# A change to a kernel

A Trainium2 kernel in raw Bass. Each change is traced through the code before it is run; then its result is given, and at the end why.

## The inputs

From the reference program:

~~~python
D_MODEL = 1024
BATCH = 1
SEQ = 1024
DEPTH = 2
DEC_BATCH = 8
DEC_SEQ = 16
PAST_LEN = 128
CHUNK = 64
N_MIXERS = 2
N_A = (DEPTH + 1) // 2
N_B = DEPTH // 2
H_A = 4
DK = D_MODEL // (2 * H_A)
DV = D_MODEL // H_A
QK_W = H_A * DK
V_W = H_A * DV
A_PROJ = 2 * QK_W + 2 * V_W + 2 * H_A
GATE_CAP = 15.0
F_BIAS = 3.0
MLP_CHUNK = 128
G_B = 4
MLP_INNER = 2 * D_MODEL
DG = MLP_INNER // G_B
D_FF = -(-8 * D_MODEL // (3 * 256)) * 256
EPS = 1e-6
kernel_name = 'hybrid_mlstm_chunkmlp_stream_step'
_drawn_inputs = setup_inputs
def setup_inputs(seed: int = 0) -> dict:
    key = jax.random.key(seed)
    ks = jax.random.split(key, 24)
    f32 = jnp.float32
    nrm = lambda k, s, sc: jax.random.normal(k, s, f32) * sc
    a_b_gate = jnp.concatenate([
        nrm(ks[8], (N_A, H_A), 0.1),
        F_BIAS + nrm(ks[9], (N_A, H_A), 0.5)], axis=-1)
    return {
        'x_prompt': nrm(ks[0], (BATCH, SEQ, D_MODEL), 1.0),
        'x_sample': nrm(ks[1], (DEC_BATCH, DEC_SEQ, D_MODEL), 1.0),
        'state_C': nrm(ks[2], (DEC_BATCH, N_A, H_A, DV, DK), 0.1),
        'state_n': nrm(ks[3], (DEC_BATCH, N_A, H_A, DK), 0.5),
        'state_m': nrm(ks[4], (DEC_BATCH, N_A, H_A), 0.5),
        'g_mix': 1.0 + nrm(ks[5], (DEPTH, D_MODEL), 0.02),
        'g_ffn': 1.0 + nrm(ks[6], (DEPTH, D_MODEL), 0.02),
        'g_final': 1.0 + nrm(ks[7], (D_MODEL,), 0.02),
        'a_w_in': nrm(ks[10], (N_A, D_MODEL, A_PROJ), D_MODEL ** -0.5),
        'a_b_gate': a_b_gate,
        'a_g_out': 1.0 + nrm(ks[11], (N_A, V_W), 0.02),
        'a_w_out': nrm(ks[12], (N_A, V_W, D_MODEL), V_W ** -0.5),
        'b_w_in': nrm(ks[13], (N_B, D_MODEL, 2 * MLP_INNER), D_MODEL ** -0.5),
        'b_g_v': 1.0 + nrm(ks[14], (N_B, MLP_INNER), 0.02),
        'b_w_s': nrm(ks[15], (N_B, G_B, MLP_CHUNK, MLP_CHUNK), MLP_CHUNK ** -0.5),
        'b_b_s': 1.0 + nrm(ks[16], (N_B, G_B, MLP_CHUNK), 0.02),
        'b_w_out': nrm(ks[17], (N_B, MLP_INNER, D_MODEL), MLP_INNER ** -0.5),
        'f_w_gu': nrm(ks[18], (DEPTH, D_MODEL, 2 * D_FF), D_MODEL ** -0.5),
        'f_w_down': nrm(ks[19], (DEPTH, D_FF, D_MODEL), D_FF ** -0.5),
    }
def setup_inputs(seed=0):
    import zlib
    import numpy as np
    out = dict(_drawn_inputs(seed))
    spreads = {}
    factors = {'g_ffn': 2.974, 'g_final': 2.865, 'a_g_out': 4.658, 'b_g_v': 2.786, 'b_b_s': 5.418}
    for name, (base, spread) in spreads.items():
        noise = np.random.default_rng([zlib.crc32(name.encode()), seed]).standard_normal(out[name].shape)
        drawn = base * np.exp(spread * noise) if base else spread * noise
        out[name] = __import__('jax').numpy.asarray(drawn.astype(out[name].dtype))
    for name, factor in factors.items():
        out[name] = (out[name] * factor).astype(out[name].dtype)
    return out
~~~

## The kernel

This version passes the check below. Parts that the changes do not touch are left out, as marked.

~~~python
from contextlib import ExitStack
import concourse.bass as bass
import concourse.mybir as mybir
from concourse.alu_op_type import AluOpType as ALU
ACT = mybir.ActivationFunctionType
F32 = mybir.dt.float32
F32R = mybir.dt.float32r
P = 128
D = 1024
KD = D // P
SEQ = 1024
DEC_B, DEC_S = 8, 16
NT = (SEQ + DEC_B * DEC_S) // P
NP = SEQ // P
TOK = NT * P
NG = 3
TG = TOK // NG
TPG = NT // NG
H, DK, DV = 4, 128, 256
QK_W, V_W = H * DK, H * DV
A_PROJ = 2 * QK_W + 2 * V_W + 2 * H
CAP = 15.0
# ... lines 23 to 27 left out
EPS = 1e-6
# ... lines 29 to 32 left out
Q_A, Q_M, Q_WI, Q_EMT, Q_WS, Q_DECAY, NQ = 0, 1, 2, 3, 4, 5, 6
# ... lines 34 to 39 left out
    def count(self, i, u, add=0):
# ... lines 41 to 93 left out
def u_pieces(i):
    return (U_PIECES_LAST, U_FREES_LAST) if type(i) is int and i == NF // 4 - 1 else (U_PIECES, U_FREES)
def splits_after(n):
    done = sum(v for k, v in SPLITS_AFTER.items() if k < n)
    return P_ORDER[done:done + SPLITS_AFTER.get(n, 0)]
LAST_K = KD - 1
PLAIN_NORMS = [0, 2]
def hi_done(n, g, k):
    return KD * NG * PLAIN_NORMS.index(n) + BY_GROUP.index((g, k)) + 1
def lo_done(n, g, k):
# ... lines 104 to 111 stand in the diff
def taken(t):
    mine = TICKETS[t] in BY_ACT
    return sum((x in BY_ACT) == mine for x in TICKETS[:t + 1])
NTICK = len(TICKETS)
N_ACT = sum(x in BY_ACT for x in TICKETS)
N_DVE = NTICK - N_ACT
def build(nc, x_prompt, x_sample, state_C, state_n, state_m, g_mix, g_ffn, g_final,
# ... lines 119 to 122 left out
    with ctx:
        def sb(name, shape, dt=F32, stack=ctx):
            return stack.enter_context(nc.sbuf_tensor(name, shape, dt))
        def sem(name):
            return ctx.enter_context(nc.semaphore(name))
# ... lines 128 to 131 left out
        ident = sb("ident", [P, P])
        ones = sb("ones", [P, P])
        gains = sb("gains", [P, G_ALL])
        r_tok = gains[:, 0:NT]
        tri = sb("tri", [P, P])
        tri_s = sb("tri_s", [P, P])
        eps_t = sb("eps_t", [P, 1])
# ... lines 139 to 176 left out
        with ExitStack() as part:
# ... lines 178 to 180 left out
            qT = pa("qT", [P, TOK])
            v_tok = pa("v_tok", [P, NT, DV + 1])
            sig_o = pa("sig_o", [P, 2, TOK])
            dmat = pa("dmat", [P, NT, P])
            qw = pa("qw", [P, TOK])
# ... lines 186 to 191 left out
            num = pa("num", [P, NT, DV + 1])
            c_nat = pa("c_nat", [P, 2, DEC_B, DK])
            with ExitStack() as sub:
                state = sb("state", [P, NT, DV + 1], F32, sub)
                c_smp = sb("c_smp", [P, DEC_B, DV + 1], F32, sub)
            with ExitStack() as sub:
                h_hi = sb("h_hi", [P, 2, TOK], F32R, sub)
            hold_h = pa("hold_h", [P, (NT + DEC_B) * (DV + 1)])
            pack = pa("pack", [P, H, NQ, NT])
            cur = pa("cur", [P, NQ, NT])
# ... lines 202 to 204 left out
            b_mem = pa("b_mem", [P, DEC_B])
            n_nat = pa("n_nat", [DEC_B, DK])
            g_bias = pa("g_bias", [2 * H, 1])
            g_h = pa("g_h", [P, 2])
            nstat = pa("nstat", [P, 6, NT])
# ... lines 210 to 217 stand in the diff
        q_blk = kT[:, 0:DEC_B * P].rearrange("p (b t) -> p b t", b=DEC_B)
        h_tail = hold_h[:, (NT + DEC_B) * (DV + 1) - 4 * P:(NT + DEC_B) * (DV + 1)]
        blk, blk_last, last = (h_tail[:, k * P:(k + 1) * P] for k in range(3))
        reset = h_tail[0:H * NT, 3 * P:4 * P]
        small = num_flat[:, 0:8 * H * NT].rearrange("p (q h c) -> p q h c", q=8, h=H)
        gtok = num_flat[:, 8 * H * NT:8 * H * NT + NT * 2 * H].rearrange("p (c g) -> p c g", c=NT)
        gT = qT
        aT = qw
        h_f = dmat[:, :, :].rearrange("p c t -> p (c t)")
        with ExitStack() as part:
            vs = sb("vs", [P, NT, NF, P], F32, part)
        with ExitStack() as part:
# ... lines 230 to 242 left out
            with ExitStack() as sub:
                rstd_b = sb("rstd_b", [P, TOK], F32, sub)
        t_tail = t_b[:, :, :].rearrange("p a t -> p (a t)")[:, G_B * P:2 * TG]
        first_block = t_tail[:, 0:G_B * DEC_S].rearrange("p (g s) -> p g s", g=G_B)
        mv = t_tail[:, 64:64 + 2 * NT].rearrange("p (c s) -> p c s", c=NT)
# ... lines 248 to 253 stand in the diff
            return ps[b % 8][:, 0:n]
        const_ok = sem("const_ok")
        x_loaded = [sem(f"x_loaded{g}") for g in range(NG)]
        rows_loaded = sem("rows_loaded")
        small_loaded = sem("small_loaded")
# ... lines 259 to 277 left out
        dve_step = sem("dve_step")
        act_step = sem("act_step")
        pool_step = sem("pool_step")
        gt_mm, gt_act, gt_scaled, gt_tr, gate_pe, gate_dve, gate_act = (
            sem(x) for x in ("gt_mm", "gt_act", "gt_scaled", "gt_tr", "gate_pe", "gate_dve", "gate_act"))
# ... lines 283 to 290 stand in the diff
        stored = sem("stored")
        g_scaled = [sem(f"g_scaled{x}") for x in range(2)]
        s_scaled = [sem(f"s_scaled{x}") for x in range(2)]
        g_silu = [sem(f"g_silu{x}") for x in range(2)]
        h_full = [sem(f"h_full{x}") for x in range(2)]
# ... lines 296 to 314 left out
        def tok(t, g):
            return t[..., g * TG:(g + 1) * TG]
        def tiles(ap):
            return ap.rearrange("p (c t) -> p c t", c=TPG)
# ... lines 319 to 332 left out
        def _(sp):
            def load(phase, i, u, src, width=P):
# ... lines 335 to 341 left out
                sp.dma_start(dst, src).then_inc(raw_loaded[r], 16)
            a_in = a_w_in[0].rearrange("(k p) n -> p k n", p=P)
            for g in range(NG):
                for c in range(TPG * g, TPG * g + TPG):
                    src = x_prompt[0, c * P:(c + 1) * P, :] if c < NP else x_sample.rearrange("b s d -> (b s) d")
                    sp.dma_start(x_in[:, c, :], src).then_inc(x_loaded[g], 16)
                if g == 0:
                    for at, src, n in ((G_MIX, g_mix.rearrange("l (k p) -> (l k) p", p=P), 2 * KD),
# ... lines 350 to 353 left out
                        sp.dma_start(gain_rows[at:at + n, :], src).then_inc(rows_loaded, 16)
                    sp.wait_ge(raw_clear, 1)
                    load(W_GATES, 0, 0, a_in[:, :, A_PROJ - 2 * H:A_PROJ], 2 * H)
            sp.dma_start(m_in[:, :], state_m[:, 0, :].unsqueeze(1).to_broadcast([DEC_B, DEC_S, H]))\
# ... lines 358 to 362 left out
            n_in = state_n[:, 0].rearrange("b h d -> h b d")
            n_to = n_sample[:, 0].rearrange("b h d -> h b d")
            def head(h):
                def load_vo(u):
                    at = 2 * QK_W + (u % 2) * P + (V_W if u >= 4 else 0)
# ... lines 368 to 377 stand in the diff
                    sp.wait_ge(c_stored, h * (16 * 5) + 1)
                for j in range(2):
                    sp.dma_start(c_nat[:, j, :, :], c_in[bass.ds(h, 1), j].rearrange("o v b d -> (o v) b d"))\
                        .then_inc(c_loaded, 16)
                sp.dma_start(n_nat[:, :], n_in[bass.ds(h, 1)].rearrange("o b d -> (o b) d")).then_inc(n_loaded, 16)
                load_vo(4)
                load_vo(5)
                for u in range(6, 8):
                    load(W_HEADS, h, u, a_out[bass.ds(h * 2 + (u - 6), 1)].rearrange("o p n -> (o p) n"))
                sp.wait_ge(t_act, h * N_ACT + taken(ticket("cfin")))
                sp.dma_start(C_prompt[0, 0].rearrange("h (j v) d -> h v j d", j=2)[bass.ds(h, 1)]
                             .rearrange("o v j d -> (o v) j d"), c_out[:, 0:2, :]).then_inc(c_stored, 16)
                sp.dma_start(n_prompt[0, 0].rearrange("h (d o) -> h d o", o=1)[bass.ds(h, 1)]
                             .rearrange("a d o -> (a d) o"), c_out[:, 2, 0:1]).then_inc(c_stored, 16)
                sp.wait_ge(t_dve, h * N_DVE + taken(ticket("un")))
# ... lines 393 to 395 left out
                sp.dma_start(n_to[bass.ds(h, 1)].rearrange("o b d -> (o b) d"), n_nat[:, :]).then_inc(c_stored, 16)
# ... lines 397 to 399 left out
            def ffn(layer, before):
# ... lines 401 to 405 left out
                def load_down(i, c):
                    sp.dma_start(w_raw[c][:, :, :].rearrange("p k n -> p (k n)"),
                                 down[bass.ds(step(i, 2, c), 1)].rearrange("o p n -> (o p) n")).then_inc(f_loaded[c], 16)
# ... lines 409 to 470 left out
            sp.dma_start(rstd_b[:, :], rstd_kept.to_broadcast([P, TOK])).then_inc(b_rstd_back, 16)
# ... lines 472 to 487 left out
        def _(pool):
# ... lines 489 to 531 left out
            def split_unit(phase, i, u, slot_free=None):
# ... lines 533 to 542 left out
                nc.gpsimd.tensor_tensor(w_lo[s][:, :, :], w_raw[r][:, :, :], w_hi[s][:, :, :].bitcast(F32),
                                        ALU.subtract).then_inc(split, 1)
# ... lines 545 to 548 left out
            def ffn(layer):
                def lower(i, pos, src):
                    pool.wait_ge(left_hi, prepared(layer, i, pos))
                    nc.gpsimd.tensor_tensor(left(layer, w_lo, pos), src, left(layer, w_hi, pos).bitcast(F32),
                                            ALU.subtract).then_inc(left_lo, 1)
# ... lines 554 to 604 left out
        def _(pe):
# ... lines 606 to 631 left out
            def row_sums(n, b=6):
                for c in range(NT):
                    pe.wait_ge(summed, NG * n + c // TPG + 1)
# ... lines 635 to 638 left out
            for c in range(NT):
# ... lines 640 to 643 left out
                if c % TPG == 0:
                    pe.wait_ge(x_loaded[c // TPG], 16 * TPG)
# ... lines 646 to 670 left out
            def gates_sums():
                pe.wait_ge(gate_dve, 1)
# ... lines 673 to 675 left out
                ins.then_inc(gate_pe, 1)
            def gates_max():
                pe.wait_ge(gate_dve, 2)
                pe.transpose(ps[6][0:H * NT, 0:P], small[:, 2, :, :].rearrange("p h c -> p (h c)"), ident[:, :])\
                    .then_inc(gate_pe, 1)
                pe.wait_ge(gate_dve, 3)
                pe.transpose(ps[6][:, P:P + H * NT], aT[0:H * NT, P:2 * P], ident[0:H * NT, 0:H * NT])\
                    .then_inc(gate_pe, 1)
            def gates_last():
                pe.wait_ge(gate_dve, 4)
                for c0, c1, m in ((0, NP, last), (NP, NT, blk_last)):
                    ins = pe.matmul(by_head(6, 2 * P)[:, :, c0:c1], m[:, :], cm[:, :, c0:c1], start=True, stop=True)
                ins.then_inc(gate_pe, 1)
            def gates_decay():
                pe.wait_ge(gate_dve, 5)
# ... lines 691 to 697 stand in the diff
                elif n == 1:
                    sum_all(0, 1, 4)
                    sum_all(0, 2, 4)
                elif n == 2:
                    pe.wait_ge(r_ready, NG)
# ... lines 703 to 710 left out
            def head(h):
                first = type(h) is int
                def turn(n):
                    if n < 3:
                        pe.wait_ge(a_evac, h * 6 + 3 + n + 1)
                        src = tok(kT[:, :], n)
                    else:
                        pe.wait_ge(a_vtmp, h * 6 + (n - 3) + 1)
                        src = v_tmp[:, (n % 2) * TG:(n % 2 + 1) * TG]
# ... lines 720 to 746 left out
                def wait_bank(t):
                    if t >= 8:
                        if TICKETS[t - 8] in BY_ACT:
                            pe.wait_ge(t_act, h * N_ACT + taken(t - 8))
                        else:
                            pe.wait_ge(t_dve, h * N_DVE + taken(t - 8))
                    elif t < 3:
                        pe.wait_ge(a_sig, h * 3 + t + 1)
                    elif t < 6:
# ... lines 756 to 768 stand in the diff
                    for c in range(g * TPG, (g + 1) * TPG):
                        ins = pe.matmul(bank(t)[:, (c % TPG) * P:(c % TPG + 1) * P], kT[:, c * P:(c + 1) * P],
                                        qT[:, c * P:(c + 1) * P], start=True, stop=True)
                    ins.then_inc(t_pe, 1)
                pe.wait_ge(c_loaded, h * 32 + 32)
                pe.wait_ge(n_loaded, h * 16 + 16)
                wait_bank(ticket("nt"))
                for k in range(4):
                    t = ticket("ctr", k)
                    wait_bank(t)
                    for b in range(2):
                        for j in range(2):
                            ins = pe.transpose(ps[t % 8][:, (2 * b + j) * P:(2 * b + j + 1) * P],
                                               c_nat[:, j, 2 * k + b, :], ident[:, :])
                    ins.then_inc(t_pe, 1)
                t = ticket("nt")
                pe.transpose(ps[t % 8][:, 0:DEC_B], n_nat[:, :], ident[0:DEC_B, 0:DEC_B]).then_inc(t_pe, 1)
                for c in range(NP):
                    t = ticket("u", c)
                    wait_bank(t)
                    pe.matmul(bank(t, DV + 1), k_tok[:, c, :], v_tok[:, c, :], start=True, stop=True)\
                        .then_inc(t_pe, 1)
                pe.wait_ge(a_kb, h + 1)
                for j in range(2):
                    for half in range(2):
                        t = ticket("us", 2 * j + half)
                        wait_bank(t)
                        pe.matmul(ps[t % 8][:, :], v_tok[:, NP, j * P:(j + 1) * P],
                                  k_blk[:, 4 * half:4 * half + 4, :], start=True, stop=True).then_inc(t_pe, 1)
                t = ticket("un")
                wait_bank(t)
                pe.matmul(ps[t % 8][0:DEC_B, 0:DK], b_mem[:, :], k_tok[:, NP, :], start=True, stop=True)\
                    .then_inc(t_pe, 1)
                t = ticket("cfin")
                wait_bank(t)
                pe.wait_ge(t_dve, h * N_DVE + taken(ticket("u", NP - 1)))
                for j in range(2):
                    ins = pe.transpose(ps[t % 8][:, j * P:(j + 1) * P], state[:, NP, j * P:(j + 1) * P], ident[:, :])
                ins.then_inc(t_pe, 1)
                for c in range(NT):
                    t = ticket("pv", c)
                    wait_bank(t)
                    if c == NP:
                        pe.wait_ge(a_qblk, h + 1)
                    pe.matmul(bank(t, DV + 1), dmat[:, c, :], v_tok[:, c, :], start=True, stop=False)
                    if c < NP:
                        ins = pe.matmul(bank(t, DV + 1), qw[:, c * P:(c + 1) * P], state[:, c, :],
                                        start=False, stop=True)
                    else:
                        for b in range(DEC_B):
                            ins = pe.matmul(bank(t, DV + 1), q_blk[:, b, :], c_smp[:, b, :],
                                            start=False, stop=(b == DEC_B - 1))
                    ins.then_inc(t_pe, 1)
                pe.wait_ge(split, W_HEADS.count(h, 5, 1))
                def o_piece(g):
                    t = ticket("o", g)
# ... lines 825 to 831 stand in the diff
                        for c in range(TPG):
                            ins = pe.transpose(bank(t)[:, c * P:(c + 1) * P],
                                               num[:, g * TPG + c, j * P:(j + 1) * P], ident[:, :])
                        ins.then_inc(t_pe, 1)
# ... lines 836 to 843 stand in the diff
                    pe.wait_ge(a_hlo, h * 6 + 2 * g + 2)
                    for j in range(KD):
                        n = KD * g + j
                        if n < 6:
                            wait_bank(max(t for t in range(NTICK) if t % 8 == n) + 8)
                        else:
                            pe.wait_ge(wd_add, h * 24 + n + 1)
                        for a in range(2):
                            ins = passes(bank(n % 6), W_HEADS.slots[6 + a], [j], lambda k: tok(h_hi[:, a, :], g),
                                         lambda k: tok(h_lo[:, a, :], g), a == 0, a == 1,
# ... lines 854 to 858 left out
            def ffn(layer, n, bank_free):
# ... lines 860 to 879 left out
                def sum_first(g):
                    pe.wait_ge(summed, NG * n + g + 1)
                    pe.matmul(bank(7 - g), ones[:, :], tok(rstd_f[:, :], g), start=True, stop=True).then_inc(r_sum, 1)
# ... lines 883 to 1042 left out
            for c in range(NT):
                for half in range(2):
# ... lines 1045 to 1050 left out
                    pe.wait_ge(n_full, KD * (c // TPG + 1))
# ... lines 1052 to 1056 left out
        def _(act):
            def norm(n, gain, added, dst, squares_free=None, b=7):
# ... lines 1059 to 1061 left out
                for g, k in BY_GROUP:
                    added(g, k)
                    out, says = (xn_hi, n_hi) if n < 4 else (x_gain, n_full)
                    act.activation(tok(out[:, k, :], g), tok(xT[:, k, :], g), ACT.Copy,
                                   scale=gains[:, gain + k:gain + k + 1]).then_inc(says, 1)
# ... lines 1067 to 1083 left out
            def turned(g, k):
                if k == 0:
# ... lines 1086 to 1093 left out
                    act.wait_ge(xt_dve, TPG * (g + 1))
                    act.wait_ge(xt_act, TPG * (g + 1))
            norm(0, G_MIX, turned, rstd_a, lambda: act.wait_ge(xt_pe, 2 * NT), 4)
            for g in range(NG):
                act.wait_ge(gt_rms, g + 1)
                if g == 0:
                    act.wait_ge(small_loaded, 32)
                    act.activation(g_bias[:, :], g_bias[:, :], ACT.Copy, scale=1.0 / CAP).then_inc(act_step, 1)
                    act.wait_ge(act_step, 1)
                act.activation(tok(gT[0:2 * H, :], g), bank(GATE_BANKS[g])[0:2 * H, :], ACT.Tanh, bias=g_bias[:, :],
                               scale=1.0 / CAP).then_inc(gt_act, 1)
            act.wait_ge(gt_scaled, 2)
            act.activation(small[:, 1, :, :], small[:, 1, :, :], ACT.Exp, scale=-1.0).then_inc(act_step, 1)
            act.wait_ge(act_step, 2)
# ... lines 1108 to 1114 stand in the diff
                    act.wait_ge(a_tr, h * 9 + 3 + n + 1)
                    g, j = n % 3, n // 3
                    act.activation(v_tok[:, g * TPG:(g + 1) * TPG, j * P:(j + 1) * P], tiles(bank(6 + (3 + n) % 2)),
                                   ACT.Copy).then_inc(a_vtok, 1)
# ... lines 1119 to 1127 stand in the diff
                    act.wait_ge(t_pe, h * NTICK + t + 1)
                    act.activation(c_smp[:, 2 * k:2 * k + 2, 0:DV],
                                   ps[t % 8][:, :].rearrange("p (b v) -> p b v", b=2), ACT.Copy).then_inc(t_act, 1)
                t = ticket("nt")
                act.wait_ge(t_pe, h * NTICK + t + 1)
                act.activation(c_smp[:, :, DV], ps[t % 8][:, 0:DEC_B], ACT.Copy).then_inc(t_act, 1)
                t = ticket("cfin")
                act.wait_ge(t_dve, h * N_DVE + taken(ticket("u", NP - 1)))
                act.wait_ge(c_stored, h * 80 + 1)
                act.activation(c_out[:, 2, 0:1], state[:, NP, DV:DV + 1], ACT.Copy).then_inc(act_step, 1)
                act.wait_ge(t_pe, h * NTICK + t + 1)
                act.activation(c_out[:, 0:2, :], ps[t % 8][:, 0:DV].rearrange("p (j v) -> p j v", j=2), ACT.Copy)\
                    .then_inc(t_act, 1)
                for c in range(NT):
                    act.wait_ge(t_dve, h * N_DVE + taken(ticket("pv", c)))
# ... lines 1143 to 1152 stand in the diff
                    act.activation(tok(sig_o[:, 1, :], g), bank(t), ACT.Sigmoid).then_inc(t_act, 1)
            def ffn(layer, n, gain, added, free):
                def round_left(i, pos, src, *slot_free):
                    act.wait_ge(*slot_free)
                    act.activation(left(layer, w_hi, pos), src, ACT.Copy).then_inc(left_hi, 1)
                def round_first(pos, *slot_free):
# ... lines 1159 to 1161 left out
                def block_hi(q):
                    for k in range(KD):
                        added(LAST_GROUP[q], k)
                        act.activation(xs_hi[:, q // 2, block_of(k // KH, q), k % KH, :], quart(xT[:, k, :], q),
                                       ACT.Copy, scale=gains[:, gain + k:gain + k + 1]).then_inc(x_his, 1)
                def squares(g):
                    act.activation(sq_ffn[g], tok(xT[:, :, :], g), ACT.Square).then_inc(squared, 1)
# ... lines 1169 to 1205 left out
                def keep_p1(i, kind):
                    for s in range(2):
# ... lines 1208 to 1211 left out
                        act.activation(piece_of(hg_hi32, s, 0), bank(4 * s, QT), ACT.Copy).then_inc(p1_kept, 1)
# ... lines 1213 to 1256 left out
                for s in range(2):
                    act.wait_ge(x_diff, 2 * layer + s + 1)
                    for k in range(KH):
                        t1 = xs_lo32[:, s, X_T1, k, :]
                        act.activation(t1, t1, ACT.Copy, scale=gains[:, gain + k:gain + k + 1]).then_inc(x_t1, 1)
# ... lines 1262 to 1293 left out
            act.activation(rs_v[:, :, 0], mv[:, :, 1], ACT.Sqrt, bias=eps_t[:, :]).then_inc(ln_root, 1)
# ... lines 1295 to 1337 left out
            for c in range(NT):
                act.wait_ge(yt_pe, 2 * c + 2)
                act.activation(y_out[:, c, D // 2:D], ps[(2 * c + 1) % 8][:, :], ACT.Copy,
                               scale=r_tok[:, c:c + 1]).then_inc(yt_act, 1)
        @block.vector
        def _(dve):
# ... lines 1344 to 1349 left out
            def add_up(n, g):
# ... lines 1351 to 1355 left out
                dve.tensor_tensor(tok(ss[:, :], g), sq[:, 0, :], sq[:, 1, :], ALU.add).then_inc(summed, 1)
            def lower(n, gain, g, k):
                dve.wait_ge(n_hi, hi_done(n, g, k))
                dve.scalar_tensor_tensor(tok(xn_lo[:, k, :], g), tok(xT[:, k, :], g), gains[:, gain + k:gain + k + 1],
                                         tok(xn_hi[:, k, :], g).bitcast(F32), ALU.mult, ALU.subtract).then_inc(n_lo, 1)
            def invert(n, dst):
                for g in range(NG):
                    add_up(n, g)
                for g in range(NG):
                    dve.wait_ge(r_root, NG * n + g + 1)
                    dve.reciprocal(tok(dst[:, :], g), tok(dst[:, :], g)).then_inc(r_ready, 1)
                dve.wait_ge(r_ready, NG * (n + 1))
            def block_lo(layer, gain, q, k):
                at = (slice(None), q // 2, block_of(k // KH, q), k % KH, slice(None))
                dve.wait_ge(x_his, 40 * layer + KD * q + k + 1)
                dve.scalar_tensor_tensor(xs_lo[at], quart(xT[:, k, :], q), gains[:, gain + k:gain + k + 1],
                                         xs_hi[at].bitcast(F32), ALU.mult, ALU.subtract).then_inc(x_los, 1)
            def turned(g):
                for c in range(g * TPG, (g + 1) * TPG):
                    dve.wait_ge(xt_pe, 2 * c + 1)
                    dve.tensor_copy(xT[:, 0:4, c * P:(c + 1) * P],
                                    ps[(2 * c) % 8][:, :].rearrange("p (k t) -> p k t", k=4)).then_inc(xt_dve, 1)
                if g == 0:
                    dve.wait_ge(gains_turned, 1)
                    dve.tensor_copy(gains[:, :], ps[6][:, 0:G_ALL]).then_inc(gains_ready, 1)
                    dve.wait_ge(gains_ready, 1)
                dve.wait_ge(xt_dve, TPG * (g + 1))
# ... lines 1383 to 1388 left out
            dve.drain().then_inc(a_fac, 1)
# ... lines 1390 to 1396 left out
            for g in range(NG):
                piece = bank(GATE_BANKS[g])[0:2 * H, :]
                dve.wait_ge(gt_mm, g + 1)
                dve.tensor_tensor(piece, piece, tok(rstd_a[0:2 * H, :], g), ALU.mult).then_inc(gt_rms, 1)
# ... lines 1401 to 1408 left out
            dve.wait_ge(gate_act, 1)
            link(dve.tensor_scalar(lf, fg, 0.0, None, ALU.min))
            dve.tensor_tensor(lf, lf, tmp, ALU.subtract).then_inc(gate_dve, 1)
            dve.wait_ge(gate_pe, 1)
            link(dve.tensor_copy(bt, ps[7][:, 0:H * NT].rearrange("p (h c) -> p h c", h=H)))
            dve.tensor_tensor(a, ig, bt, ALU.subtract).then_inc(gate_dve, 1)
            dve.wait_ge(gate_pe, 2)
            link(dve.tensor_copy(aT[0:H * NT, 0:P], ps[6][0:H * NT, 0:P]))
            dve.tensor_tensor_scan(aT[0:H * NT, P:2 * P], reset[:, :], aT[0:H * NT, 0:P], -BIG, ALU.min, ALU.max)\
                .then_inc(gate_dve, 1)
            dve.wait_ge(gate_pe, 3)
            dve.tensor_copy(cm, ps[6][:, P:P + H * NT].rearrange("p (h c) -> p h c", h=H)).then_inc(gate_dve, 1)
            dve.wait_ge(gate_pe, 4)
# ... lines 1422 to 1436 left out
            dve.tensor_tensor(pack[:, :, Q_WI, :], mp, pack[:, :, Q_M, :], ALU.subtract)
            link(dve.tensor_tensor(mt, bt, pack[:, :, Q_M, :], ALU.add))
            dve.tensor_scalar(pack[:, :, Q_EMT, :], mt, -1.0, None, ALU.mult)
            dve.tensor_tensor(pack[:, :, Q_WS, :], a, ml, ALU.subtract)
            dve.tensor_tensor(pack[:, :, Q_DECAY, :], mp, ml, ALU.subtract).then_inc(gt_scaled, 1)
            dve.wait_ge(gate_act, 2)
            dve.tensor_tensor(dmat[:, 0, 0:H * DEC_B].rearrange("p (h b) -> p h b", h=H),
                              b_first[:, :].unsqueeze(1).to_broadcast([P, H, DEC_B]),
                              pack[:, :, Q_DECAY, NP].unsqueeze(2).to_broadcast([P, H, DEC_B]), ALU.mult)\
                .then_inc(gate_dve, 1)
            dve.wait_ge(gate_pe, 5)
            dve.tensor_copy(dec_s[:, :, :].rearrange("p h b -> p (h b)"), ps[6][:, 0:H * DEC_B])
            dve.tensor_copy(dec8[0:DEC_B, :], ps[6][0:DEC_B, P:P + H])
            dve.tensor_scalar(tri[:, :], tri[:, :], -BIG, BIG, ALU.mult, ALU.add)
# ... lines 1451 to 1457 stand in the diff
                step = 0
                def hlink(ins):
                    nonlocal step
                    step += 1
                    ins.then_inc(dve_step, 1)
                    dve.wait_ge(dve_step, h * HEAD_STEPS + (base + step))
                hlink(dve.tensor_copy(cur[:, :, :].rearrange("p q c -> p (q c)"),
                                      pack[:, :, :, :].rearrange("p h q c -> p (h q c)")
                                      [:, bass.ds(h * (NQ * NT), NQ * NT)]))
                dve.tensor_copy(g_h[:, :], gains[:, bass.ds(h * 2 + G_OUT, 2)])
                dve.tensor_copy(nstat[:, 4, 0:DEC_B],
                                dec_s[:, :, :].rearrange("p h b -> p (h b)")[:, bass.ds(h * DEC_B, DEC_B)])
                hlink(dve.tensor_copy(nstat[0:DEC_B, 5, 0:1], dec8[0:DEC_B, bass.ds(h, 1)]))
                def q(k):
                    return cur[:, k, :].unsqueeze(2)
# ... lines 1473 to 1478 left out
                def k_evac(g):
                    dve.wait_ge(a_mm, h * 15 + 3 + g + 1)
                    times_rms(tok(kT[:, :], g), 3 + g, g).then_inc(a_evac, 1)
# ... lines 1482 to 1486 left out
                def weigh_k(g):
                    dve.wait_ge(a_tr, h * 9 + g + 1)
                    dve.tensor_tensor(k_tok[:, g * TPG:(g + 1) * TPG, :], tiles(bank(6 + g % 2)),
                                      q(Q_WS)[:, g * TPG:(g + 1) * TPG, :].to_broadcast([P, TPG, P]), ALU.mult)\
# ... lines 1491 to 1498 left out
                k_evac(2)
                weigh_k(1)
                v_evac(0)
                weigh_k(2)
                for n in range(1, 6):
# ... lines 1504 to 1540 stand in the diff
                for c in range(NP):
                    t = ticket("u", c)
                    dve.wait_ge(t_pe, h * NTICK + t + 1)
                    dve.scalar_tensor_tensor(state[:, c + 1, :], state[:, c, :], cur[:, Q_DECAY, c:c + 1],
                                             bank(t, DV + 1), ALU.mult, ALU.add).then_inc(t_dve, 1)
                    dve.wait_ge(t_dve, h * N_DVE + taken(t))
                for j in range(2):
                    for half in range(2):
                        t = ticket("us", 2 * j + half)
                        bs = slice(4 * half, 4 * half + 4)
                        dve.wait_ge(t_pe, h * NTICK + t + 1)
                        hlink(dve.tensor_tensor(c_nat[:, j, bs, :], c_nat[:, j, bs, :],
                                                nstat[:, 4, bs].unsqueeze(2).to_broadcast([P, 4, DK]), ALU.mult))
                        dve.tensor_tensor(c_nat[:, j, bs, :], c_nat[:, j, bs, :],
                                          ps[t % 8][:, :].rearrange("p (b d) -> p b d", b=4), ALU.add)\
                            .then_inc(t_dve, 1)
                t = ticket("un")
                dve.wait_ge(t_pe, h * NTICK + t + 1)
                dve.scalar_tensor_tensor(n_nat[:, :], n_nat[:, :], nstat[0:DEC_B, 5, 0:1], ps[t % 8][0:DEC_B, 0:DK],
                                         ALU.mult, ALU.add).then_inc(t_dve, 1)
                hlink(dve.memset(q_blk[:, :, :], 0.0))
                for b in range(DEC_B):
                    sl = slice(b * DEC_S, (b + 1) * DEC_S)
                    ins = dve.tensor_copy(q_blk[:, b, sl], qw[:, NP * P + b * DEC_S:NP * P + (b + 1) * DEC_S])
                ins.then_inc(a_qblk, 1)
                for c in range(NT):
                    t = ticket("pv", c)
                    dve.wait_ge(t_pe, h * NTICK + t + 1)
                    dve.tensor_copy(num[:, c, :], bank(t, DV + 1)).then_inc(t_dve, 1)
                dve.wait_ge(t_dve, h * N_DVE + taken(ticket("pv", NT - 1)))
                ssq, r, t2, std = (nstat[:, k, :] for k in range(4))
# ... lines 1572 to 1587 stand in the diff
                    times_rms(bank(t), t, g).then_inc(a_oscaled, 1)
# ... lines 1589 to 1595 stand in the diff
                        buf = h_f[:, j * TG:(j + 1) * TG]
                        dve.wait_ge(t_pe, h * NTICK + t + 1)
                        if j == 1:
                            dve.wait_ge(t_act, h * N_ACT + taken(ticket("o", g)))
                        dve.scalar_tensor_tensor(buf, bank(t), g_h[:, j:j + 1], tok(sig_o[:, j, :], g),
                                                 ALU.mult, ALU.mult).then_inc(t_dve, 1)
                        dve.wait_ge(t_dve, h * N_DVE + taken(t))
                        hlink(dve.tensor_copy(tok(h_hi[:, j, :], g), buf))
                        dve.tensor_tensor(tok(h_lo[:, j, :], g), buf, tok(h_hi[:, j, :], g).bitcast(F32),
                                          ALU.subtract).then_inc(a_hlo, 1)
                for n in range(24):
                    g, j = n // KD, n % KD
                    dve.wait_ge(wd_mm, h * 24 + n + 1)
                    dve.tensor_tensor(tok(xT[:, j, :], g), tok(xT[:, j, :], g), bank(n % 6), ALU.add)\
# ... lines 1610 to 1617 left out
            def ffn(layer, n, gain):
# ... lines 1619 to 1628 left out
                for g in range(NG):
                    dve.wait_ge(r_root, NG * n + g + 1)
                    dve.reciprocal(tok(rstd_f[:, :], g), tok(rstd_f[:, :], g)).then_inc(r_ready, 1)
# ... lines 1632 to 1644 left out
                def hidden_lo(i, at, s, o):
                    dve.wait_ge(h_his[layer], step(i, 8, at + 1))
                    dve.tensor_tensor(piece_of(hg_lo, s, o), piece_of(hidden32, s, o),
                                      piece_of(hg_hi, s, o).bitcast(F32), ALU.subtract).then_inc(h_los[layer], 1)
# ... lines 1649 to 1655 left out
                def sum_lo(s, x, his):
                    dve.wait_ge(x_his, 40 * layer + 32 + his)
                    dve.tensor_tensor(xs_lo[:, s, x, :, :], right(s, x), xs_hi[:, s, x, :, :].bitcast(F32),
                                      ALU.subtract).then_inc(x_los, 1)
# ... lines 1660 to 1669 left out
                for s in range(2):
                    dve.tensor_tensor(right(s, X_T1), quart(xT[:, 0:KH, :], 2 * s + 1), quart(xT[:, 0:KH, :], 2 * s),
                                      ALU.subtract).then_inc(x_diff, 1)
# ... lines 1673 to 1703 left out
                def body(i):
                    before_mixer = layer == 0 and type(i) is int
                    for kind in range(2):
# ... lines 1707 to 1739 left out
                        for s in range(2):
                            for n_, (j, o) in enumerate(((P2, 0), (P3, 2), (P4, 3))):
                                at = 2 + 3 * s + n_
                                dve.wait_ge(prod_mm[j], product(layer, i, kind, s))
                                dve.tensor_tensor(bank(4 * s + o, QT), bank(4 * s + o, QT), piece_of(hg_hi32, s, o),
                                                  ALU.add).then_inc(u_added, 1)
# ... lines 1746 to 1801 left out
            def scale_u(i, n):
                g = u_pieces(i)[0][n][1]
                dve.wait_ge(bu_mm, i * 12 + n + 1)
                dve.tensor_tensor(bank(n % 6), bank(n % 6), tok(rstd_b[:, :], g), ALU.mult).then_inc(bu_scaled, 1)
# ... lines 1806 to 1821 left out
            for c in range(NT):
# ... lines 1823 to 1827 left out
                for q in range(0, 4, 2):
                    t = 4 * c + q
                    dve.wait_ge(mx_mm, t + 1)
                    dve.tensor_copy(vs[:, c, FPG * q:FPG * (q + 1), :],
                                    ps[6 + t % 2][:, :].rearrange("p (f t) -> p f t", f=FPG)).then_inc(mx_dve, 1)
# ... lines 1833 to 1835 left out
            def gate_u(i, n):
# ... lines 1837 to 1856 left out
                dve.tensor_tensor(piece, tiles(buf), tiles(bank(n % 6)), ALU.mult).then_inc(bu_gate, 1)
# ... lines 1858 to 1865 left out
            for n in range(12):
                gate_u(NF // 4 - 1, n)
                for g, f in splits_after(n):
                    dve.wait_ge(ps_hi, P_ORDER.index((g, f)) + 1)
                    dve.tensor_tensor(p_lo[:, g * TPG:(g + 1) * TPG, f, :], vs[:, g * TPG:(g + 1) * TPG, f, :],
                                      tiles(tok(p_hi[:, f, :], g)).bitcast(F32), ALU.subtract).then_inc(ps_lo, 1)
            def project(i, n):
# ... lines 1873 to 1875 left out
                dve.tensor_tensor(out, out, bank(n), ALU.add).then_inc(bo_add, 1)
# ... lines 1877 to 1889 left out
            dve.reciprocal(r_tok[:, :], r_tok[:, :]).then_inc(y_done, 1)
# ... lines 1891 to 1915 left out
~~~

## The check

Each version is built for the chip and then run in the instruction-level simulator with its race detector on. The run must end, and the outputs must be finite and agree with the reference within bounds. A version can fail by a data race, a semaphore race, a deadlock, NaN or inf, wrong values, a read of memory that it has not written, or a refusal by the build. The simulator fills memory that was never written with NaN and refuses most reads of bytes that still belong to an earlier tile.

## Change 1, to the kernel above

~~~diff
--- before.py
+++ after.py
@@ -104,8 +104,8 @@
     return hi_done(n, g, k)
 LN_DVE = [NP, 0, 2, 4, 6]
 LN_ACT = [1, 3, 5, 7]
-TICKETS = (["mb"] * 3 + ["wib"] * 3 + ["s"] * 3 + ["ctr"] * 4 + ["nt"] + ["u"] * NP + ["us"] * 4 + ["un", "cfin"]
-           + ["pv"] * NT + ["o"] * 2 + ["ht"] * 2 + ["o"] + ["ht"] * 4)
+TICKETS = (["s"] * 3 + ["ctr"] * 4 + ["nt"] + ["u"] * NP + ["us"] * 4 + ["un", "cfin"]
+           + ["pv"] * NT + ["o"] * 2 + ["ht"] * 4 + ["o"] + ["ht"] * 2)
 BY_ACT = {"ctr", "nt", "cfin", "o"}
 def ticket(name, k=0):
     return [t for t, x in enumerate(TICKETS) if x == name][k]
@@ -210,8 +210,7 @@
             m_out = pa("m_out", [P, 2, H])
             m_in = pa("m_in", [P, H])
         num_flat = num[:, :, :].rearrange("p c v -> p (c v)")
-        diag = num_flat[:, 0:NT * P].rearrange("p (c t) -> p c t", c=NT)
-        diag2 = qw[:, :].rearrange("p (c t) -> p c t", c=NT)
+        m_row = num_flat[:, 0:NT * P]
         k_blk = num_flat[:, NT * P:NT * P + DEC_B * DK].rearrange("p (b d) -> p b d", b=DEC_B)
         c_out = qT[:, 0:3 * P].rearrange("p (j v) -> p j v", j=3)
         v_tmp = dmat[:, :, :].rearrange("p c t -> p (c t)")
@@ -248,6 +247,7 @@
         rs_v = t_tail[:, 96:96 + 3 * NT].rearrange("p (c s) -> p c s", c=NT)
         RQ = INNER // 4
         row_buf = [w_s_in[:, :, :].rearrange("p g s -> p (g s)"), t_b[:, :, :].rearrange("p a t -> p (a t)")[:, 0:RQ]]
+        row_kept = nc.dram_tensor("row_kept", [H, NQ, TOK], F32, kind="Internal").ap()
         rstd_kept = nc.dram_tensor("rstd_kept", [1, TOK], F32, kind="Internal").ap()
         ps = [ctx.enter_context(nc.psum_tensor(f"ps{b}", [P, 512], F32)) for b in range(8)]
         def bank(b, n=TG):
@@ -283,8 +283,8 @@
         a_mm, a_evac, a_vtmp, a_sig = sem("a_mm"), sem("a_evac"), sem("a_vtmp"), sem("a_sig")
         a_tr, a_ktok, a_vtok = sem("a_tr"), sem("a_ktok"), sem("a_vtok")
         t_pe, t_act, t_dve = sem("t_pe"), sem("t_act"), sem("t_dve")
-        a_diag, a_dargs, a_exp, a_qblk, a_kb = (
-            sem(x) for x in ("a_diag", "a_dargs", "a_exp", "a_qblk", "a_kb"))
+        a_dargs, a_exp, a_qblk, a_kb = (sem(x) for x in ("a_dargs", "a_exp", "a_qblk", "a_kb"))
+        rows_kept, m_back, wi_back, den_sq = sem("rows_kept"), sem("m_back"), sem("wi_back"), sem("den_sq")
         a_ssq, a_fac, a_hlo, a_sqrt = sem("a_ssq"), sem("a_fac"), sem("a_hlo"), sem("a_sqrt")
         wd_mm, wd_add = sem("wd_mm"), sem("wd_add")
         c_loaded, n_loaded, c_stored = sem("c_loaded"), sem("n_loaded"), sem("c_stored")
@@ -368,10 +368,22 @@
                     load(W_HEADS, h, u, a_in[:, :, bass.ds(h * DV + at, P)])
                 for u, col in enumerate((h * DK, h * DK + QK_W)):
                     load(W_HEADS, h, u, a_in[:, :, bass.ds(col, P)])
+                if type(h) is int:
+                    sp.wait_ge(gate_act, 3)
+                    for k in range(2):
+                        sp.dma_start(row_kept[2 * k:2 * k + 2].rearrange("h q (c p) -> (h q c) p", p=P),
+                                     aT[0:2 * NQ * NT, k * P:(k + 1) * P])\
+                            .then_inc(rows_kept, 16)
                 load_vo(2)
+                if type(h) is int:
+                    sp.wait_ge(rows_kept, 32)
+                    sp.wait_ge(gate_dve, 6)
+                else:
+                    sp.wait_ge(t_pe, h * NTICK)
+                sp.dma_start(m_row, row_kept[bass.ds(h, 1), Q_M, :].to_broadcast([P, TOK])).then_inc(m_back, 16)
+                sp.dma_start(qw[:, :], row_kept[bass.ds(h, 1), Q_WI, :].to_broadcast([P, TOK])).then_inc(wi_back, 16)
                 load_vo(3)
                 if type(h) is int:
-                    sp.wait_ge(gate_dve, 6)
                     sp.dma_start(m_prompt[0], m_out[0:1, 0, :]).then_inc(stored, 16)
                     sp.dma_start(m_sample[:, 0, :], m_out[0:P:DEC_S, 1, :]).then_inc(stored, 16)
                 else:
@@ -691,7 +703,13 @@
                 pe.matmul(ps[6][:, 0:H * DEC_B], ones[:, :], dmat[:, 0, 0:H * DEC_B], start=True, stop=True)
                 pe.matmul(ps[6][0:DEC_B, P:P + H], b_first[:, :], pack[:, :, Q_DECAY, NP], start=True, stop=True)\
                     .then_inc(gate_pe, 1)
+                rows = pack[:, :, :, :].rearrange("p h q c -> p (h q c)")
+                n = 2 * NQ * NT
+                for k in range(2):
+                    ins = pe.transpose(ps[7][0:n, k * P:(k + 1) * P], rows[:, k * n:(k + 1) * n], ident[:, :])
+                ins.then_inc(gate_pe, 1)
                 pe.wait_ge(gate_dve, 6)
+                pe.wait_ge(gate_act, 3)
             def between(n):
                 if n == 0:
                     sum_all(0, 0, 4)
@@ -756,13 +774,6 @@
                         pe.wait_ge(a_vtmp, h * 6 + t + 1)
                     else:
                         pe.wait_ge(a_vtok, h * 6 + 6)
-                for name, src in (("mb", diag), ("wib", diag2)):
-                    pe.wait_ge(a_diag, h * 2 + (1 if name == "mb" else 2))
-                    for g in range(NG):
-                        t = ticket(name, g)
-                        wait_bank(t)
-                        pe.matmul(bank(t), ones[:, :], src[:, g * TPG:(g + 1) * TPG, :], start=True, stop=True)\
-                            .then_inc(t_pe, 1)
                 for g in range(NG):
                     t = ticket("s", g)
                     wait_bank(t)
@@ -825,7 +836,7 @@
                     wait_bank(t)
                     unit_piece(W_HEADS, 5, g, t).then_inc(t_pe, 1)
                 def output_turn(g):
-                    pe.wait_ge(a_fac, h + 2)
+                    pe.wait_ge(a_fac, h * 3 + (g + 2))
                     for j in range(2):
                         t = ticket("ht", 2 * g + j)
                         wait_bank(t)
@@ -836,8 +847,8 @@
                 o_piece(0)
                 o_piece(1)
                 output_turn(0)
+                output_turn(1)
                 o_piece(2)
-                output_turn(1)
                 output_turn(2)
                 pe.wait_ge(split, W_HEADS.count(h, 7, 1))
                 for g in range(NG):
@@ -1108,7 +1119,8 @@
             act.activation(small[:, 1, :, :], small[:, 1, :, :], ACT.Ln, bias=ones[:, 0:1]).then_inc(gate_act, 1)
             act.wait_ge(gt_scaled, 3)
             act.activation(pack[:, :, Q_WI:NQ, :], pack[:, :, Q_WI:NQ, :], ACT.Exp).then_inc(gate_act, 1)
-            act.wait_ge(gate_act, 2)
+            act.wait_ge(gate_pe, 6)
+            act.activation(aT[0:2 * NQ * NT, 0:2 * P], ps[7][0:2 * NQ * NT, 0:2 * P], ACT.Copy).then_inc(gate_act, 1)
             act.drain().then_inc(c_stored, 1)
             with act.Fori(0, H) as h:
                 for n in range(6):
@@ -1119,9 +1131,10 @@
                 for g in range(NG):
                     act.wait_ge(a_oscaled, h * 6 + g + 1)
                     act.activation(tok(sig_o[:, 0, :], g), bank(g), ACT.Sigmoid).then_inc(a_sig, 1)
-                for g in range(NG):
-                    act.wait_ge(a_dargs, h * 3 + g + 1)
-                    act.activation(dmat[:, g * TPG:(g + 1) * TPG, :], dmat[:, g * TPG:(g + 1) * TPG, :], ACT.Exp)\
+                for c in range(NT):
+                    if c == 0 or c == NP:
+                        act.wait_ge(a_dargs, h * 2 + (1 if c < NP else 2))
+                    act.activation(dmat[:, c, :], dmat[:, c, :], ACT.Exp, bias=cur[:, Q_A, c:c + 1], scale=-1.0)\
                         .then_inc(a_exp, 1)
                 for k in range(4):
                     t = ticket("ctr", k)
@@ -1143,10 +1156,11 @@
                     act.activation(v_tok[:, c, 0:DV], num[:, c, 0:DV], ACT.Square, accum_out=nstat[:, 0, c:c + 1])\
                         .then_inc(a_ssq, 1)
                 act.wait_ge(a_qblk, h + 1)
-                act.wait_ge(a_fac, h + 1)
-                act.wait_ge(a_sqrt, h * 2 + 1)
-                act.activation(nstat[:, 3, :], nstat[:, 2, :], ACT.Sqrt, bias=eps_t[:, :], scale=1.0 / DV)\
-                    .then_inc(a_sqrt, 1)
+                act.wait_ge(a_fac, h * 3 + 1)
+                act.wait_ge(a_sqrt, h * 3 + 1)
+                act.activation(nstat[:, 1, :], nstat[:, 1, :], ACT.Square, scale=EPS ** 0.5).then_inc(den_sq, 1)
+                act.wait_ge(a_sqrt, h * 3 + 2)
+                act.activation(nstat[:, 3, :], nstat[:, 2, :], ACT.Sqrt).then_inc(a_sqrt, 1)
                 for g in range(NG):
                     t = ticket("o", g)
                     act.wait_ge(a_oscaled, h * 6 + 3 + g + 1)
@@ -1451,7 +1465,7 @@
             dve.tensor_scalar(tri_s[:, :], tri_s[:, :], -BIG, BIG, ALU.mult, ALU.add)
             dve.memset(v_tok[:, :, DV:DV + 1], 1.0).then_inc(gate_dve, 1)
             dve.wait_ge(gate_dve, 6)
-            HEAD_STEPS = 21
+            HEAD_STEPS = 18
             base = n_link
             def head(h):
                 last_head = type(h) is int
@@ -1504,37 +1518,21 @@
                     v_evac(n)
                 dve.tensor_tensor(k_blk, k_tok[:, NP, :].unsqueeze(1).to_broadcast([P, DEC_B, DK]),
                                   b_mem[:, :].unsqueeze(2).to_broadcast([P, DEC_B, DK]), ALU.mult).then_inc(a_kb, 1)
-                eye = ident[:, :].unsqueeze(1).to_broadcast([P, NT, P])
-                dve.tensor_tensor(diag, eye, q(Q_M).to_broadcast([P, NT, P]), ALU.mult).then_inc(a_diag, 1)
-                dve.tensor_tensor(diag2, eye, q(Q_WI).to_broadcast([P, NT, P]), ALU.mult).then_inc(a_diag, 1)
                 for g in range(NG):
                     dve.wait_ge(a_mm, h * 15 + 12 + g + 1)
                     times_rms(bank(g), g, g).then_inc(a_oscaled, 1)
                 dve.wait_ge(a_tr, h * 9 + 9)
-                for g in range(NG):
-                    t = ticket("mb", g)
-                    dve.wait_ge(t_pe, h * NTICK + t + 1)
-                    part = dmat[:, g * TPG:(g + 1) * TPG, :]
-                    if g < NG - 1:
-                        ins = dve.tensor_tensor(part, tri[:, :].unsqueeze(1).to_broadcast([P, TPG, P]), tiles(bank(t)),
-                                                ALU.add)
-                    else:
-                        dve.tensor_tensor(part[:, 0:2, :], tri[:, :].unsqueeze(1).to_broadcast([P, 2, P]),
-                                          tiles(bank(t))[:, 0:2, :], ALU.add)
-                        ins = dve.tensor_tensor(part[:, 2, :], tri_s[:, :], tiles(bank(t))[:, 2, :], ALU.add)
-                    ins.then_inc(t_dve, 1)
-                    dve.wait_ge(t_dve, h * N_DVE + taken(t))
-                    dve.tensor_tensor(part, q(Q_A)[:, g * TPG:(g + 1) * TPG, :].to_broadcast([P, TPG, P]), part,
-                                      ALU.subtract).then_inc(a_dargs, 1)
-                for g in range(NG):
-                    t = ticket("wib", g)
-                    dve.wait_ge(t_pe, h * NTICK + ticket("wib", NG - 1) + 1)
-                    dve.tensor_tensor(tok(qw[:, :], g), tok(qT[:, :], g), bank(t), ALU.mult).then_inc(t_dve, 1)
-                dve.wait_ge(t_dve, h * N_DVE + taken(ticket("wib", NG - 1)))
+                dve.wait_ge(m_back, h * 16 + 16)
+                rows = m_row.rearrange("p (c t) -> p c t", c=NT)
+                dve.tensor_tensor(dmat[:, 0:NP, :], rows[:, 0:NP, :], tri[:, :].unsqueeze(1).to_broadcast([P, NP, P]),
+                                  ALU.add).then_inc(a_dargs, 1)
+                dve.tensor_tensor(dmat[:, NP, :], rows[:, NP, :], tri_s[:, :], ALU.add).then_inc(a_dargs, 1)
+                dve.wait_ge(wi_back, h * 16 + 16)
+                hlink(dve.tensor_tensor(qw[:, :], qT[:, :], qw[:, :], ALU.mult))
                 for g in range(NG):
                     t = ticket("s", g)
                     dve.wait_ge(t_pe, h * NTICK + t + 1)
-                    dve.wait_ge(a_exp, h * 3 + g + 1)
+                    dve.wait_ge(a_exp, h * NT + TPG * (g + 1))
                     part = dmat[:, g * TPG:(g + 1) * TPG, :]
                     dve.tensor_tensor(part, part, tiles(bank(t)), ALU.mult).then_inc(t_dve, 1)
                 hlink(dve.memset(state[:, 0, :], 0.0))
@@ -1572,16 +1570,16 @@
                 den = num[:, :, DV]
                 hlink(dve.tensor_scalar(r, den, -1.0, None, ALU.mult))
                 hlink(dve.tensor_tensor(r, r, den, ALU.max))
-                hlink(dve.tensor_tensor(r, r, cur[:, Q_EMT, :], ALU.max))
-                hlink(dve.reciprocal(r, r))
+                dve.tensor_tensor(r, r, cur[:, Q_EMT, :], ALU.max).then_inc(a_sqrt, 1)
                 dve.wait_ge(a_ssq, h * NT + NT)
-                hlink(dve.tensor_tensor(t2, ssq, r, ALU.mult))
-                dve.tensor_tensor(t2, t2, r, ALU.mult).then_inc(a_sqrt, 1)
-                dve.wait_ge(a_sqrt, h * 2 + 2)
+                dve.wait_ge(den_sq, h + 1)
+                dve.scalar_tensor_tensor(t2, ssq, 1.0 / DV, r, ALU.mult, ALU.add).then_inc(a_sqrt, 1)
+                dve.wait_ge(a_sqrt, h * 3 + 3)
                 hlink(dve.reciprocal(std, std))
-                hlink(dve.tensor_tensor(r, r, std, ALU.mult))
-                dve.tensor_tensor(num[:, :, 0:DV], num[:, :, 0:DV], r.unsqueeze(2).to_broadcast([P, NT, DV]), ALU.mult)\
-                    .then_inc(a_fac, 1)
+                for g in range(NG):
+                    part = num[:, g * TPG:(g + 1) * TPG, 0:DV]
+                    dve.tensor_tensor(part, part, std.unsqueeze(2)[:, g * TPG:(g + 1) * TPG, :]
+                                      .to_broadcast([P, TPG, DV]), ALU.mult).then_inc(a_fac, 1)
                 def scale_o(g):
                     t = ticket("o", g)
                     dve.wait_ge(t_pe, h * NTICK + t + 1)
@@ -1589,7 +1587,7 @@
                 scale_o(0)
                 scale_o(1)
                 for g in range(NG):
-                    if g == 1:
+                    if g == 2:
                         scale_o(2)
                     for j in range(2):
                         t = ticket("ht", 2 * g + j)
~~~

### Trace

1. Hunks in order.
- TICKETS: "mb" and "wib" go, and "ht" and the third "o" are reordered; banks are `t % 8`.
- `diag`/`diag2` are replaced by `m_row = num_flat[:, 0:1152]`.
- New DRAM `row_kept [H, NQ, TOK]`.
- Semaphores: `a_diag` out; `rows_kept`, `m_back`, `wi_back`, `den_sq` in.
- SP: stores `aT` to `row_kept`, then broadcasts it into `m_row` and `qw`.
- PE gates: two transposes into ps[7], sixth `gate_pe`, wait `gate_act` 3.
- PE head: diagonal matmuls removed; `a_fac` waited per group; turn 1 before o 2.
- ACT: copy ps[7] to `aT`; nine Exp with bias `cur[:, Q_A]`; Square, then Sqrt, on `nstat`.
- DVE: HEAD_STEPS 18, new `dmat`/`qw` code, norm algebra, `scale_o(2)` at g == 2.

2. Tickets. New numbering: s 0-2, ctr 3-6, nt 7, u 8-15, us 16-19, un 20, cfin 21, pv 22-30, o 31-32, ht 33-36, o 37, ht 38-39; NTICK = 40. PE order is s, ctr, nt, u, us, un, cfin, pv, o0, o1, turn 0 (33,34), turn 1 (35,36), o2 (37), turn 2 (38,39): the same. DVE takes s, u, us, un, pv, ht in order; ACT takes ctr, nt, cfin, o in order. So `taken` counts correctly on both.

3. Banks at the head's start. Tickets 0-2 wait `a_sig`, which closes the Sigmoid reads of banks 0-2. Tickets 3-5 wait `a_vtmp, h*6+t+1`, and 6-7 wait `a_vtok, h*6+6`; these now cover ctr 0-2, ctr 3 and nt. u at t = 8 comes after the `a_vtok` wait, so `v_tok` is ready. Middle trip: t = 11 waits ctr 0 through `t_act`, t = 22 waits t = 14 through `t_dve`. Last: t = 39 waits t = 31 (o0, ACT).

4. Banks at the head's end. `max(t ...)+8` for n = 0..5 picks 32, 33, 34, 35, 36, 37: o1, ht0-3, o2. Could banks 6 and 7 (tickets 38, 39) be overwritten by the next head's turns? turn(0) waits `a_evac, h*6+3+0+1`, which DVE reaches only after it has consumed those tickets. Closed.

5. Is there a cycle around o2? DVE runs scale_o(0), scale_o(1), ht 33-36, scale_o(2), ht 38-39. PE's o2 waits ticket 29 (pv 7), long consumed. ACT's third Sigmoid waits `a_oscaled, h*6+6`, given by scale_o(2), before DVE waits `t_act` for g = 2. No cycle.

6. PE gates. `pack` has 4*6*9 = 216 columns; each transpose reads 128 x 108 and writes 108 x 128 in ps[7], at columns 0 and 128. PE has passed `gate_dve` 5, whose instruction follows DVE's wait on `gate_act` 2, so the exponentials are done. One old ps[7] reader, `tensor_copy(bt, ...)`, ended before `gate_dve` 2. PE's new wait on `gate_act` 3 keeps ps[7] until ACT has read it. DVE's `gate_pe` 5 is met by the fifth increment alone.

7. Can ACT's wait for `gate_pe` 6, placed before its loop, hang? Loop work on ACT starts at `a_tr, h*9+4`, which needs `a_vtmp` from DVE's head, after `gate_dve` 6, after `gate_pe` 5. So nothing before the gates can need ACT's loop. SP's wait for `gate_act` 3 stands after units 0 and 1. Unit 2's first piece needs a bank that DVE frees only after `gate_dve` 6, if the six-bank rotation of `bank(n % 6)` holds there; lines 720-746 are left out and the exact call place cannot be seen.

8. `aT` is `qw`. Last reader was the PE transpose giving `gate_pe` 3; ACT writes after 6. SP reads after `gate_act` 3, both DMAs raise `rows_kept`, and SP waits 32 before the broadcast reads `row_kept` and overwrites `qw`. The Trainium skill's DMA page says a DMA reading what another wrote needs its full completion count; 32 is the sum of both in full. Row (h q c), column p holds `pack[p, h, q, c]`, which `"h q (c p) -> (h q c) p"` puts at token c*128+p. Layout right.

9. `m_row` overlaps `small` and `gtok` (0..359). SP waits `gate_dve` 6, after the gate arithmetic. `k_blk` begins at 1152, so it is disjoint. For h > 0 SP waits `t_pe, h*NTICK`: 40 tickets per head, the last being the ht transposes of `num`. ACT's Square read and DVE's scaling precede them through `a_ssq` and `a_fac`; `qw`'s readers (pv and the `q_blk` copies) precede them too. The previous head's wd matmuls read `h_hi` and `h_lo`; where `h_lo` lies is left out. The wait has no cycle: units 6 and 7 of head h-1 were loaded earlier.

10. DVE `dmat`. After `a_tr, h*9+9` PE has read all of `v_tmp`, so `dmat` is free. `m_back, h*16+16` covers `m_row`. Two `a_dargs` per head: ACT waits h*2+1 at c = 0 and h*2+2 at c = 8. Exp computes exp(-(m+tri)+a), the same value as a-(tri+m). DVE waits `a_exp, h*9+3(g+1)`: 3, 6, 9 in head 0. `cur` was written and linked at head start, and its next write comes after DVE waited for all nine.

11. `qw = qT * qw`. Are `qT`'s evacuations complete? DVE's wait on `a_tr` 9 follows PE's waits on `a_vtmp`, later DVE increments than the q evacuation. `hlink` then orders the `q_blk` copies; PE's pv comes after DVE's later `t_dve` increments. `c_out` over `qT` waits for u's last ticket, past this multiply.

12. Links. cur 1, dec8 1, qw 1, state memset 1, us 4, q_blk 1, r 2, reciprocal 1, h_hi 6: total 18 = HEAD_STEPS.

13. Norm algebra. Formerly num/den divided by sqrt(mean((num/den)^2)+eps); now num/sqrt(ssq/DV + eps*den^2). Equal for den > 0. `a_sqrt` per head: DVE max gives 1, DVE t2 gives 2, ACT Sqrt gives 3; ACT waits 3h+1 and 3h+2, DVE 3h+3. t2 waits `den_sq, h+1` before reading the squared row, and no increment can overtake. ACT's Sqrt overwrites `nstat` row 3 after `a_fac, h*3+1`, i.e. after the previous head's three scalings.

14. `a_fac` starts at 1 from the drain, then three per head: PE waits 3h+2, 3h+3, 3h+4. Each turn reads only its own group of `num`. Right.

15. Operands: DMA touches only SBUF and DRAM; ACT reads PSUM as fp32; a [1, TOK] DRAM row broadcast to P is the form used with `rstd_kept`; scale and bias are an immediate and a [P,1] column. Nothing illegal appears.

16. Weighing. Every count closes: tickets, links, `a_exp`, `a_fac`, `a_sqrt`. The riskiest new access is the broadcast DMA over `num` and `qw` while the previous head is finishing; `sp.wait_ge(t_pe, h * NTICK)` closes it. Residual doubt lies in the unprinted aliases and the unprinted place of the gate calls. The forecast is a pass.

Verdict before the run: it passes the check (chance of passing: 85 in 100).

### Result

The version passed the check. It also gave the right result on a Trainium2 chip.

## Why change 1 passed

A near version failed with a data race:

~~~text
PsumBankConflict: PSUM bank conflict (core 0): DVE READ(ps6) and the earlier PE WRITE(ps6) both use PSUM bank 6, partitions 0-31, and nothing orders them: the earlier instruction is PE instruction #313 and engine DVE is only synchronized with PE instructions through #311.
Prior Instruction I-1608 :  PE Matmult out=[dt.float32@ps6_set+384:[[512, 108], [1, 128]]] in=[dt.float32@ident_set:[[128, 128], [1, 128]], dt.float32@pack_set+108:[[216, 128], [1, 108]]] start_tensor_calc=True stop_tensor_calc=True is_transpose=True tile_size=(128, 128) tile_position=(0, 0)  update:S[gate_pe]++1
[cut]
~~~

From that version to this one:

~~~diff
--- before.py
+++ after.py
@@ -707,7 +707,8 @@
                 n = 2 * NQ * NT
                 for k in range(2):
-                    ins = pe.transpose(ps[6][0:n, (2 + k) * P:(3 + k) * P], rows[:, k * n:(k + 1) * n], ident[:, :])
+                    ins = pe.transpose(ps[7][0:n, k * P:(k + 1) * P], rows[:, k * n:(k + 1) * n], ident[:, :])
                 ins.then_inc(gate_pe, 1)
                 pe.wait_ge(gate_dve, 6)
+                pe.wait_ge(gate_act, 3)
             def between(n):
                 if n == 0:
@@ -1120,5 +1121,5 @@
             act.activation(pack[:, :, Q_WI:NQ, :], pack[:, :, Q_WI:NQ, :], ACT.Exp).then_inc(gate_act, 1)
             act.wait_ge(gate_pe, 6)
-            act.activation(aT[0:2 * NQ * NT, 0:2 * P], ps[6][0:2 * NQ * NT, 2 * P:4 * P], ACT.Copy).then_inc(gate_act, 1)
+            act.activation(aT[0:2 * NQ * NT, 0:2 * P], ps[7][0:2 * NQ * NT, 0:2 * P], ACT.Copy).then_inc(gate_act, 1)
             act.drain().then_inc(c_stored, 1)
             with act.Fori(0, H) as h:
~~~

The fragile place is the pair of new PE transposes in the gates block. They follow the matmul that raises `gate_pe` to 5, and DVE then reads `ps[6][:, 0:H * DEC_B]` and `ps[6][0:DEC_B, P:P + H]` having waited only for 5.

The near version wrote the transposes into ps[6], columns 256 to 511. Its message names that pair: a DVE read of ps6 and a PE write at `ps6_set+384` with input `pack_set+108`, which is the k = 1 transpose. DVE was synchronized through #311, likely the `gate_pe` 5 matmul, and the write was #313. The columns are disjoint, but the bank is the same. The PSUM page of the Trainium skill and the message agree that two engines must be ordered per bank × quadrant, not per address.

Here the transposes go to `ps[7][0:n, k * P:(k + 1) * P]`. A printed earlier DVE reader of ps[7], `tensor_copy(bt, ...)`, is linked before `gate_dve` 2, and PE has passed 5. ACT reads after `gate_pe` 6. PE goes on only after `pe.wait_ge(gate_act, 3)`, so later writes of ps[7] follow ACT's copy. The near version lacked this wait as well; ps[7] without the wait is not run.

The trace in hindsight. Step 6 decided it: it followed ps[7] through one old DVE reader, ACT's copy and PE's wait on `gate_act` 3, and set `gate_pe` 5 apart from 6. It did not ask what ps[6] would have done, and step 16 ranked the broadcast DMA as riskiest instead.

Recounted: 40 tickets, 18 links, `a_exp` 3, 6, 9, and `a_fac` waits 3h+2 to 3h+4.

Step 7 rested on left-out lines for where the gates are called, step 9 for where `h_lo` lies, and step 11 for the q evacuation. The pass settles these doubts for the simulator, and the correct chip result is consistent with it.

To carry over. When PE work is added after an increment that another engine already waits on, list that engine's PSUM reads and writes after the wait. Put the new output in a bank that none of them touches, and make PE's later use of that bank wait for its reader.
